# A change to a kernel

A Trainium2 kernel in Tile. Each change is traced through the code before it is run; then its result is given, and at the end why.

## The inputs

From the reference program:

~~~python
D_MODEL = 1024
BATCH = 1
SEQ = 512
DEPTH = 1
DEC_BATCH = 1
DEC_SEQ = 32
PAST_LEN = 128
CHUNK = 64
N_META = 16
D_MIX = D_MODEL
RET_HEADS = 4
RET_DK = 128
RET_DV = 128
MLA_HEADS = 4
MLA_NOPE = 128
MLA_ROPE = 64
MLA_V = 128
MLA_Q_LORA = 256
MLA_KV_LORA = 128
D_FF = 2816
ROPE_BASE = 10000.0
LN_EPS = 1e-5
RMS_EPS = 1e-6
Q_BLOCK = 128
DN_ALPHA = (2 * DEPTH) ** 0.25
DN_BETA = (8 * DEPTH) ** -0.25
OFF_KR = RET_HEADS * RET_DK
OFF_VR = 2 * RET_HEADS * RET_DK
OFF_GR = OFF_VR + RET_HEADS * RET_DV
OFF_CQ = OFF_GR + RET_HEADS * RET_DV
OFF_CKV = OFF_CQ + MLA_Q_LORA
OFF_KPE = OFF_CKV + MLA_KV_LORA
D_IN = OFF_KPE + MLA_ROPE
kernel_name = "hymba_retnet_mla_macaron_deepnorm_stream_step"
_drawn_inputs = setup_inputs
def setup_inputs(seed: int = 0) -> dict:
    key = jax.random.key(seed)
    ks = jax.random.split(key, 23)
    nrm = lambda k, shape, s=1.0: jax.random.normal(k, shape, jnp.float32) * s
    gain = lambda k, n: 1.0 + 0.02 * jax.random.normal(k, (n,), jnp.float32)
    return {
        "x_prompt": nrm(ks[0], (BATCH, SEQ, D_MODEL)),
        "x_sample": nrm(ks[1], (DEC_BATCH, DEC_SEQ, D_MODEL)),
        "cache_mla_ckv": nrm(ks[2], (DEC_BATCH, PAST_LEN, MLA_KV_LORA)),
        "cache_mla_kpe": nrm(ks[3], (DEC_BATCH, PAST_LEN, MLA_ROPE)),
        "state_ret": nrm(ks[4], (DEC_BATCH, RET_HEADS, RET_DK, RET_DV), 0.3),
        "meta_tokens": nrm(ks[5], (N_META, D_MODEL)),
        "ffn1_w_in": nrm(ks[6], (D_MODEL, 2 * D_FF), D_MODEL ** -0.5),
        "ffn1_w_out": nrm(ks[7], (D_FF, D_MODEL), DN_BETA * D_FF ** -0.5),
        "ln1_g": gain(ks[8], D_MODEL),
        "ln1_b": nrm(ks[9], (D_MODEL,), 0.02),
        "w_mix_in": nrm(ks[10], (D_MODEL, D_IN), D_MODEL ** -0.5),
        "ret_gn_g": gain(ks[11], RET_HEADS * RET_DV),
        "mla_q_norm_g": gain(ks[12], MLA_Q_LORA),
        "mla_w_uq": nrm(ks[13], (MLA_Q_LORA, MLA_HEADS * (MLA_NOPE + MLA_ROPE)), MLA_Q_LORA ** -0.5),
        "mla_kv_norm_g": gain(ks[14], MLA_KV_LORA),
        "mla_w_ukv": nrm(ks[15], (MLA_KV_LORA, MLA_HEADS * (MLA_NOPE + MLA_V)), MLA_KV_LORA ** -0.5),
        "w_mix_out": nrm(ks[16], (D_MIX, D_MODEL), DN_BETA * D_MIX ** -0.5),
        "ln2_g": gain(ks[17], D_MODEL),
        "ln2_b": nrm(ks[18], (D_MODEL,), 0.02),
        "ffn2_w_in": nrm(ks[19], (D_MODEL, 2 * D_FF), D_MODEL ** -0.5),
        "ffn2_w_out": nrm(ks[20], (D_FF, D_MODEL), DN_BETA * D_FF ** -0.5),
        "ln3_g": gain(ks[21], D_MODEL),
        "ln3_b": nrm(ks[22], (D_MODEL,), 0.02),
    }
def setup_inputs(seed=0):
    import zlib
    import numpy as np
    out = dict(_drawn_inputs(seed))
    spreads = {}
    factors = {'cache_mla_kpe': 2.852,
     'ret_gn_g': 8.0,
     'mla_q_norm_g': 8.0,
     'mla_kv_norm_g': 2.854,
     'ln2_g': 2.844,
     'ln2_b': 2.862,
     'ln3_g': 2.747,
     'ln3_b': 2.828}
    for name, (base, spread) in spreads.items():
        noise = np.random.default_rng([zlib.crc32(name.encode()), seed]).standard_normal(out[name].shape)
        drawn = base * np.exp(spread * noise) if base else spread * noise
        out[name] = __import__('jax').numpy.asarray(drawn.astype(out[name].dtype))
    for name, factor in factors.items():
        out[name] = (out[name] * factor).astype(out[name].dtype)
    return out
~~~

## The kernel

This version passes the check below. Parts that the changes do not touch are left out, as marked.

~~~python
import math
from contextlib import ExitStack
import numpy as np
import concourse.bass as bass
import concourse.tile as tile
from concourse import mybir
from concourse._compat import with_exitstack
F32 = mybir.dt.float32
F32R = mybir.dt.float32r
I32 = mybir.dt.int32
AF = mybir.ActivationFunctionType
ALU = mybir.AluOpType
AX = mybir.AxisListType
PSUM = bass.MemoryType.PSUM
P = 128
D = 1024
DFF = 2816
NM = 16
SEQ = 512
DEC = 32
PAST = 128
T = NM + SEQ + DEC
TQ = SEQ + DEC
KD = D // P
KF = DFF // P
NH = 4
ALPHA = 2.0 ** 0.25
LN_EPS = 1e-5
RMS_EPS = 1e-6
SC = 192.0 ** -0.5
DKS = 128.0 ** -0.5
NEG = -3.0e38
MAGIC = 1595932665.0
RS0, RS1 = 0.703952253, 2.38924456
# ... lines 35 to 42 stand in the diff
LAT_LANE = 4000.0
LAT_SM, LAT_PK, LAT_R0, LAT_R1, LAT_R2, LAT_R3, LAT_G, LAT_LN = 5000.0, 1500.0, 2500.0, 2500.0, 3000.0, 4500.0, 1500.0, 5500.0
NA = 288
HB = T // 2
HM = NM // 2
# ... lines 48 to 55 stand in the diff
class Weave:
    def __init__(self):
        self.t = 0.0
        self.tasks = []
    def spawn(self, prio, gen, after=0.0):
        self.tasks.append([prio, self.t + after, gen])
    def run(self):
        while self.tasks:
            best, soon = None, None
            for k in self.tasks:
                r = k[1]() if callable(k[1]) else k[1]
                if r is None:
                    continue
                if r <= self.t:
                    if best is None or k[0] < best[0]:
                        best = k
                elif soon is None or r < soon:
                    soon = r
            if best is None:
                assert soon is not None
# ... lines 76 to 83 left out
def trunk(ctx, tc, xa, xb, w1f, w1, w1o, wmix, wuq, wukv, wmo, w2, w2o, lnp, gng, qg, kvg,
          ckvc, kpec, st0, tabs, dmask, kdec, ident_d,
          o_y, o_ckv, o_kpe, o_ps, o_ss):
    nc = tc.nc
    lg = _gamma()
    wv = Weave()
# ... lines 90 to 96 stand in the diff
    pp = ctx.enter_context(tc.tile_pool(name="pp", bufs=8, space=PSUM))
    cnt = [0]
    def nm(s):
        cnt[0] += 1
# ... lines 101 to 108 stand in the diff
        return tmp.tile([P, NA], F32, tag="half", name=nm(s))[:, :n]
    def bank(s="ps"):
        return pp.tile([P, 512], F32, tag="ps", name=nm(s))
    def f32(ap):
        return ap.bitcast(F32)
    def mm(out, lhsT, rhs, start, stop, more=False):
        n = rhs.shape[-1]
        nc.tensor.matmul(out, lhsT, rhs, start=start, stop=stop, skip_group_check=more)
        wv.t += max(110.0, n / 2.4 + 11.7) if rhs.dtype == F32R else max(98.0, n / 0.6 + 8.0)
    def tr(out, in_, idt):
        nc.tensor.transpose(out, in_, idt)
        wv.t += max(58.0, idt.shape[-1] / 1.2)
    def load_raw(src, nb):
# ... lines 122 to 141 stand in the diff
        mm(ps, wh, x[:, 0, cs], start, False, more)
        mm(ps, wh, x[:, 1, cs], False, False, more)
        mm(ps, wl, x[:, 0, cs], False, stop, more)
    def split(x, cs, src, eng=None):
        nc.scalar.copy(x[:, 0, cs], src)
        (eng or nc.vector).tensor_tensor(out=x[:, 1, cs], in0=src, in1=f32(x[:, 0, cs]), op=ALU.subtract)
    xr = [[xp_.tile([P, NA], F32, tag="xr", name=nm("xr")) for _ in range(KD)] for _ in range(2)]
    xs = [[None] * KD, [None] * KD]
    warm = cst.tile([P, P], F32, name="warm")
    nc.vector.memset(warm, 0.0)
    table = cst.tile([P, 2], F32, name="table")
    nc.vector.memset(table, 0.0)
    nc.scalar.copy(table[:, 0:1], table[:, 1:2])
    wps = bank("warm")
# ... lines 156 to 172 stand in the diff
    ones = {}
    for n in (1024, 256, 128):
        ones[n] = cst.tile([P, P], F32, name=f"ones{n}")
        nc.gpsimd.memset(ones[n], 1.0 / n)
    avg = cst.tile([P, P], F32R, name="avg")
    nc.vector.tensor_copy(avg, ones[256])
    one1 = cst.tile([P, P], F32, name="one1")
    nc.gpsimd.memset(one1, 1.0)
    lnt = cst.tile([P, 6, KD], F32, name="lnt")
    nc.sync.dma_start(lnt, lnp)
    for i in range(0, 6, 2):
        nc.vector.tensor_scalar(lnt[:, i], lnt[:, i], RS, None, ALU.mult)
    gn_sb = cst.tile([P, NH], F32, name="gn_sb")
    nc.sync.dma_start(gn_sb, gng)
# ... lines 187 to 213 left out
    class LayerNorm:
        def __init__(self, x, xt, cs, ln_i, eps, scale, wide, sink=None, quick=False):
# ... lines 216 to 224 left out
        def hi(self, m):
            return self.x[m][:, self.cs]
        def part(self, m, ps):
            if self.scaled[m]:
                nc.vector.tensor_tensor(self.hi(m), self.hi(m), ps[:, :self.n], ALU.add)
            else:
                nc.vector.scalar_tensor_tensor(self.hi(m), self.hi(m), self.scale, ps[:, :self.n], ALU.mult, ALU.add)
            self.scaled[m] = True
        def add(self, m, ps):
            n = self.n
            self.part(m, ps)
            self.added += 1
            if self.c is not None:
                self.moments(m)
            elif m == 1:
                self.s = tmp.tile([P, NA], F32R, tag="half", name=nm("lns"))[:, :n]
                nc.vector.tensor_tensor(out=self.s, in0=self.hi(0), in1=self.hi(1), op=ALU.add)
                wv.spawn(1, self.centre(), 4000.0)
        def centre(self):
# ... lines 244 to 251 stand in the diff
                else:
                    nc.vector.scalar_tensor_tensor(self.hi(m), self.hi(m), self.scale, self.c, ALU.mult, ALU.subtract)
                    self.scaled[m] = True
            for m in range(self.added):
                self.moments(m)
# ... lines 257 to 271 stand in the diff
            n = self.n
            mu = bank("lnmu")
            mb = half(n, "lnmb")
            if self.wide:
                mm(mu[:, :n], ones[1024], self.d, True, True)
                st = bank("lnms")
                mm(st[:, :n], ones[1024], self.q, True, True)
                m2, r, ra, rw = [t[:, i, :n] for t in [tp.tile([P, 2, NA], F32, tag="big", name=nm("lnt"))
                                                       for _ in range(2)] for i in range(2)]
                nc.scalar.activation(m2, mu[:, :n], AF.Square)
                nc.scalar.copy(mb, mu[:, :n])
                nc.vector.scalar_tensor_tensor(m2, st[:, :n], self.eps, m2, ALU.add, ALU.subtract)
                rsqrt(m2, r, ra, rw)
            else:
                pt = n // 4
                st = bank("lnst")
# ... lines 288 to 290 left out
                mm(mu[:, :n], ones[1024], self.d, True, True)
                m2 = sm.tile([P, 4], F32, tag="ln_dm", name=nm("lndm"))[:pt]
                nc.scalar.activation(m2, st[:pt, 0:4], AF.Square)
                nc.scalar.copy(mb, mu[:, :n])
                v = sm.tile([P, 4], F32, tag="ln_v", name=nm("lnv"))[:pt]
                nc.vector.scalar_tensor_tensor(v, st[:pt, 4:8], self.eps, m2, ALU.add, ALU.subtract)
                dg = half(n, "lndg")
# ... lines 298 to 304 stand in the diff
                yield 2800.0
                rb = bank("lnr")
                mm(rb[:, :n], one1[:pt, :], dg[:pt, :n], True, True)
                r = rb[:, :n]
            li = self.ln_i
# ... lines 310 to 316 stand in the diff
                        fo = tp.tile([P, 2, NA], F32, tag="big", name=nm("fo"))
                    if m % 3 == 2:
                        nc.vector.tensor_scalar(fo[:, m % 2, :n], self.hi(m), g, b, ALU.mult, ALU.add)
                    else:
                        nc.scalar.activation(fo[:, m % 2, :n], self.hi(m), AF.Identity, bias=b, scale=g)
                    if m % 2:
                        self.sink(m, fo[:, :, :n])
                else:
                    nc.scalar.activation(self.hi(m), self.hi(m), AF.Identity, bias=b, scale=g)
                    self.xt[m] = pair("x")
                    split(self.xt[m], slice(0, n), self.hi(m), nc.gpsimd if m % 2 else nc.vector)
            self.done = wv.t + LAT_LN
# ... lines 329 to 344 stand in the diff
        h = [[None] * KF, [None] * KF]
        ts = {}
        def col(x, k, hf):
            return x[hf][k][:, cs[hf]]
        def sums():
# ... lines 350 to 361 stand in the diff
            return xs[int(name[2]) - 1][b if name[1] == "1" else b + KQ]
        def product(ps, w, name, start=True):
# ... lines 364 to 471 stand in the diff
                j += 1
            yield from out(k0, nk, g == len(GROUPS) - 1)
            k0 += nk
    both = [slice(HM, HM + HB), slice(HM + HB, TW)]
    own = [slice(0, HB), slice(0, HB)]
    live = [slice(HM, HB), slice(0, HQ)]
    live_t = [slice(NM, HM + HB), slice(HM + HB, T)]
    hq = [slice(0, HQ), slice(HQ, TQ)]
    fr = slice(NM, NM + SEQ)
    sa = slice(NM + SEQ, T)
    mix = [[None] * 8, [None] * 8]
    done = {}
    def rope(dst, src_ps, cs, cos, sin, blk):
        n = cs.stop - cs.start
        t = half(n, "rope")
        for a in range(0, P, 2 * blk):
            lo_, hi_ = slice(a, a + blk), slice(a + blk, a + 2 * blk)
            nc.vector.tensor_tensor(t[lo_], src_ps[hi_], sin[hi_, cs], ALU.mult)
            nc.vector.tensor_tensor(t[hi_], src_ps[lo_], sin[lo_, cs], ALU.mult)
        nc.vector.tensor_tensor(dst, src_ps, cos[:, cs], ALU.mult)
        nc.gpsimd.tensor_tensor(out=dst, in0=dst, in1=t, op=ALU.add)
    def wrap(t):
        nc.gpsimd.tensor_copy(t[:, 0:HM], t[:, T:TW])
    def softmax(pr, pieces):
        two = len(pieces) == 2
        mx = sm.tile([P, 2], F32, tag="mx", name=nm("mx"))
        for i, (ps, c) in enumerate(pieces):
# ... lines 499 to 501 left out
        su = sm.tile([P, 2], F32, tag="su", name=nm("su"))
        n = 0
        for i, (ps, c) in enumerate(pieces):
# ... lines 505 to 507 left out
        if two:
            nc.vector.tensor_tensor(su[:, 0:1], su[:, 0:1], su[:, 1:2], ALU.add)
        rc = sm.tile([P, 1], F32, tag="rc", name=nm("rc"))
        nc.vector.reciprocal(rc, su[:, 0:1])
        nc.vector.tensor_scalar(pr[:, :n], pr[:, :n], rc, None, ALU.mult)
    def mixer(lns):
        ckv = big(TW, s="ckv")
        kpe = big(TW, s="kpe")
        cqr = [big(s="cqr") for _ in range(2)]
# ... lines 517 to 523 stand in the diff
        seq += [(wmo, 0), (wmo, 1), (wmo, 2)]
        ahead = []
        def fetch(n):
            while seq and len(ahead) < n:
                t, i = seq.pop(0)
                ahead.append(load_w(t[i], KD))
        rt = [big(TW, s="rt") for _ in range(4)]
        for i in range(4):
            nc.sync.dma_start(rt[i], tabs[i])
        cos1, sin1, cos2, sin2 = rt
        dm_sb = big(4 * P, "dm")
        nc.sync.dma_start(dm_sb, dmask[0])
        qd_sb = big(4 * P, "qd")
        nc.sync.dma_start(qd_sb, dmask[1])
        cc = cst.tile([P, PAST], F32, name="cc")
        nc.sync.dma_start(cc, ckvc)
        kc_pe = cst.tile([P, PAST], F32, name="kc_pe")
# ... lines 541 to 571 stand in the diff
            fetch(1 if len(seq) > 12 else 3 if len(seq) < 4 else 2)
            for hf in range(2):
                ps = bank()
                n = cols[hf].stop - cols[hf].start
                for k in range(KD):
                    mm3(ps[:, :n], w, k, xs[hf][k], cols[hf], k == 0, k == KD - 1)
                    if k % 2:
                        yield 0
                evac(hf, ps[:, :n])
        def latents():
            wk = load_raw(wukv, KD)
            wq = [load_w(wuq[i], 6) for i in range(2)]
            sq = []
            for t in (ckv, cqr[0], cqr[1]):
                s = big(s="sq")
                nc.scalar.activation(s, t[:, :T], AF.Square)
                sq.append(s)
# ... lines 589 to 607 left out
            for i, dg in enumerate(dgs):
                for c0, n in ((0, 4 * pt), (4 * pt, pt)):
                    ps = bank("bc")
                    mm(ps[:, :n], one1[:pt, :], dg[:pt, c0:c0 + n], True, True)
                    cs = slice(c0, c0 + n)
                    if i == 0:
                        nc.vector.scalar_tensor_tensor(ckv[:, cs], ckv[:, cs], kvg_sb, ps[:, :n], ALU.mult, ALU.mult)
                    else:
                        for q in range(2):
                            nc.vector.scalar_tensor_tensor(cqr[q][:, cs], cqr[q][:, cs], qg_sb[:, q:q + 1],
                                                           ps[:, :n], ALU.mult, ALU.mult)
            nc.sync.dma_start(o_ckv, ckv[:, :T])
            cq = [[pair("cq") for _ in range(2)] for _ in range(2)]
            for hf in range(2):
                for i in range(2):
                    split(cq[hf][i], slice(0, HQ), cqr[i][:, NM + hf * HQ:NM + hf * HQ + HQ])
            yield 2000.0
            kn = [big(s="kn") for _ in range(NH)]
            for h in range(NH):
                for hf in range(2):
                    ps = bank()
                    c = slice(hf * HB, hf * HB + HB)
                    mm(ps[:, :HB], wk[:, h * P:h * P + P], ckv[:, c], True, True)
                    nc.scalar.copy(kn[h][:, c], ps[:, :HB])
                    yield 0
# ... lines 633 to 639 stand in the diff
            for m in range(6):
                for hf in range(2):
                    cq_c = slice(NM + hf * HQ, NM + hf * HQ + HQ)
                    ps = bank()
                    for k in range(2):
                        mm3(ps[:, :HQ], wq[k], m, cq[hf][k], slice(0, HQ), k == 0, k == 1)
                    if m < NH:
                        nc.scalar.copy(qn[m][:, hq[hf]], ps[:, :HQ])
                    else:
                        rope(qr[m - NH][:, hq[hf]], ps[:, :HQ], cq_c, cos2, sin2, 32)
                    yield 0
            vt = []
            for a in [ckv[:, 0:NM], ckv[:, sa], cc] + [ckv[:, NM + P * j:NM + P * j + P] for j in range(4)]:
# ... lines 653 to 659 stand in the diff
            vmeta, vnew, vcache, vfr = vt[0], vt[1], vt[2], vt[3:]
            for h in range(NH):
                for hf in range(2):
                    mix[hf][NH + h] = pair("mix")
            yield from sample(qn, qr, kn, kcn, vmeta, vnew, vcache)
            def lane(hs):
                for h in hs:
                    for i in range(4):
                        yield from block(h, i, qn, qr, kn, vmeta, vfr)
                    done["mla", h] = wv.t + 1500.0
            for j, hs in enumerate(LANES[1:]):
                wv.spawn(3, lane(hs), LAT_LANE)
            yield from lane(LANES[0])
        def sample(qn, qr, kn, kcn, vmeta, vnew, vcache):
            ps = bank("sc")
            for h in range(NH):
                a = slice(32 * h, 32 * h + 32)
                pb = slice(64 * (h % 2), 64 * (h % 2) + 64)
# ... lines 678 to 707 left out
        def block(h, i, qn, qr, kn, vmeta, vfr):
            pb = slice(64 * (h % 2), 64 * (h % 2) + 64)
# ... lines 710 to 748 left out
        def retain(h, q, k, vv, gs):
# ... lines 750 to 755 left out
            for c in range(4):
                cs = slice(NM + P * c, NM + P * c + P)
# ... lines 758 to 775 left out
            for c in range(4):
                cs = slice(NM + P * c, NM + P * c + P)
# ... lines 778 to 792 left out
            for c in range(4):
                cs = slice(c * P, c * P + P)
# ... lines 795 to 808 left out
            for c in range(4):
                cs = slice(c * P, c * P + P)
# ... lines 811 to 817 left out
            for c in range(5):
                src, p = (o[:, c * P:c * P + P], P) if c < 4 else (os_, DEC)
# ... lines 820 to 825 left out
            on = big(4 * P, "on")
            for c in range(4):
                nc.vector.tensor_scalar(on[:, c * P:c * P + P], o[:, c * P:c * P + P], mv[:, c, 0:1], r[:, c:c + 1],
                                        ALU.subtract, ALU.mult)
            ons = half(P, "ons")
            nc.vector.tensor_scalar(ons[:DEC], os_, mv[:DEC, 4, 0:1], r[:DEC, 4:5], ALU.subtract, ALU.mult)
            yield LAT_R3
            yield lambda: done.get(("gate", h))
            g = gs[h]
            ont = bank("ont")
            for c in range(4):
                tr(ont[:, c * P:c * P + P], on[:, c * P:c * P + P], ident)
            tr(ex[:, 0:DEC], ons[:DEC], ident[:DEC, :DEC])
            nc.vector.tensor_tensor(g[:, 0:SEQ], g[:, 0:SEQ], ont, ALU.mult)
            nc.vector.tensor_tensor(g[:, SEQ:TQ], g[:, SEQ:TQ], ex[:, 0:DEC], ALU.mult)
            for hf in range(2):
                mix[hf][h] = pair("mix")
# ... lines 843 to 855 stand in the diff
            yield from unit(lambda hf, ps: rope(k[:, both[hf]], ps, both[hf], cos1, sin1, 64))
            wrap(k)
# ... lines 858 to 869 stand in the diff
                    ps = [bank() for _ in range(4)]
                    for i, key in enumerate(order):
                        yield lambda: done.get(key)
                        if i == 5:
                            ws += [load_w(wmo[m], KD, True) for m in range(4, 8)]
                        k = key[1] + (0 if key[0] == "ret" else NH)
                        for u in range(4):
                            mm3(ps[u][:, :HQ], ws[u], k, mix[hf][k], slice(0, HQ), i == 0, i == 7)
                    for u in range(2):
                        lns[hf].add(u, ps[u])
                    for u in range(2, 4):
                        lns[hf].add(u, ps[u])
                else:
                    for m in range(m0, m0 + 4):
                        ps = bank()
                        for k in range(8):
                            mm3(ps[:, :HQ], ws[m], k, mix[hf][k], slice(0, HQ), k == 0, k == 7)
# ... lines 887 to 899 stand in the diff
        ws = yield from mix_out(l2, ahead)
        def sink(hf):
            return lambda m, y: nc.sync.dma_start(o_y[m - 1:m + 1, :, hq[hf]].rearrange("k p n -> p k n"), y)
        l3 = [LayerNorm(xr[hf], None, tail[hf], 2, 4.0 * LN_EPS, 2.0 * ALPHA, WIDE[2 + hf], sink(hf)) for hf in range(2)]
        yield from ffn(lambda k, u: (ws[u], k), lambda i: w2[i], w2o, tail, l3, [l.ready for l in l2])
    wv.spawn(5, program())
    with tc.manual_schedule(engines={mybir.EngineType.PE}):
        wv.run()
def _tables():
    lg = _gamma()
    def ang(d):
        inv = (10000.0 ** (-np.arange(0, d, 2, dtype=np.float32) / np.float32(d))).astype(np.float32)
        meta, rest = np.arange(NM), np.concatenate([np.arange(NM, NM + SEQ), NM + PAST + np.arange(DEC)])
        pos = np.concatenate([meta[HM:], meta[:HM], rest, meta[HM:]]).astype(np.float32)
        return (inv[:, None] * pos[None, :]).astype(np.float32).astype(np.float64)
    a1, a2 = ang(128), ang(64)
    cos1 = np.concatenate([np.cos(a1)] * 2, 0)
    sin1 = np.concatenate([np.sin(a1), -np.sin(a1)], 0)
    cos2 = np.concatenate([np.cos(a2)] * 4, 0)
    sin2 = np.concatenate([np.sin(a2), -np.sin(a2)] * 2, 0)
# ... lines 920 to 927 left out
    for h in range(NH):
        for n, c in enumerate((P, NM, DEC)):
            kd[:c, h, n] = np.exp(lg[h] * (c - 1.0 - i[:c])) * DKS
        kd[:NM, h, 1] = np.roll(kd[:NM, h, 1], HM)
    return tabs, dm.reshape(2, P, NH * P).astype(np.float32), kd.astype(np.float32), np.eye(P, dtype=np.float32)
def _tiles(w):
    k, m = w.shape
    return np.ascontiguousarray(
        w.reshape(k // P, P, m // P, P).transpose(2, 1, 0, 3)).reshape(m // P, P, k // P * P)
def _cols(v):
    return np.ascontiguousarray(v.reshape(-1, P).T)
_OUTS = [("o_y", (KD, P, TQ)), ("o_ckv", (P, T)), ("o_kpe", (64, T)), ("o_ps", (NH, P, P)), ("o_ss", (NH, P, P))]
def kernel(**inp):
    import concourse.bacc as bacc
    from concourse.bass_utils import run_bass_kernel_spmd
    a = {k: np.asarray(v) for k, v in inp.items()}
    meta = a["meta_tokens"]
    xa = np.concatenate([meta[:HM], a["x_prompt"][0], a["x_sample"][0], meta[HM:]], 0)
    def inter(w):
        t = _tiles(w)
# ... lines 948 to 954 stand in the diff
    for h in range(NH):
        for u in range(4):
            cols.append(wm[:, 512 * u + P * h:512 * u + P * h + P])
    wmix = _tiles(np.concatenate(cols, 1))
    uq = a["mla_w_uq"].reshape(2, P, NH, 192)
    wuq = np.ascontiguousarray(np.concatenate(
        [uq[..., :128].reshape(2, P, 512), uq[..., 128:].reshape(2, P, 256)], -1))
    ukv = a["mla_w_ukv"].reshape(P, NH, 2, P)
    wukv = np.ascontiguousarray(ukv.transpose(0, 2, 1, 3)).reshape(P, 2 * NH * P)
    lnp = np.ascontiguousarray(np.stack(
        [_cols(a[n]) for n in ("ln1_g", "ln1_b", "ln2_g", "ln2_b", "ln3_g", "ln3_b")], 1))
    kpt = a["cache_mla_kpe"][0].T
    tabs, dmask, kdec, eye = _tables()
    ins = {
        "xa": np.ascontiguousarray(xt[:, :, :HB]), "xb": np.ascontiguousarray(xt[:, :, HB:]),
        "w1f": w1f, "w1": w1, "w1o": _tiles(a["ffn1_w_out"]), "wmix": wmix,
        "wuq": wuq, "wukv": wukv, "wmo": _tiles(a["w_mix_out"]),
        "w2": inter(a["ffn2_w_in"]), "w2o": _tiles(a["ffn2_w_out"]), "lnp": lnp,
# ... lines 973 to 985 left out
    ckv = np.roll(r["o_ckv"].T[:NM], HM, 0), r["o_ckv"].T[NM:]
    kpe = np.roll(r["o_kpe"].T[:NM], HM, 0), r["o_kpe"].T[NM:]
    ckv, kpe = np.concatenate(ckv, 0), np.concatenate(kpe, 0)
# ... lines 989 to 991 left out
~~~

## The check

Each version is built for the chip and then run in the instruction-level simulator with its race detector on. The run must end, and the outputs must be finite and agree with the reference within bounds. A version can fail by a data race, a semaphore race, a deadlock, NaN or inf, wrong values, a read of memory that it has not written, or a refusal by the build. The simulator fills memory that was never written with NaN and refuses most reads of bytes that still belong to an earlier tile. Tile gives a tile its slot at its first write; tiles of one tag take their slots in the order in which the code first writes them, while other ready work may be reordered; a deadlock over slots is found when the kernel is built.

## Change 1, to the kernel above

~~~diff
--- before.py
+++ after.py
@@ -35,8 +35,8 @@
 RS = -0.375 * RS0
 NBIG = 45
 NHALF = 12
-NPART = 26
-NRAW = 4
+NWK = 12
+NRAW = 5
 NWARM = 9
 WIDE = (False, False, True, False)
 LANES = ((0, 2), (1, 3))
@@ -48,8 +48,8 @@
 TW = T + HM
 HQ = TQ // 2
 KQ = KD // 2
-NFIRST = 4
-GROUPS = (8, 8, 6)
+NCONV = 3
+GROUPS = (8, 6, 8)
 def _gamma():
     lg = np.log(1.0 - np.exp2(-5.0 - np.arange(NH, dtype=np.float32))).astype(np.float32)
     return lg.astype(np.float64)
@@ -90,7 +90,7 @@
     cst = ctx.enter_context(tc.tile_pool(name="cst", bufs=1))
     tp = ctx.enter_context(tc.tile_pool(name="tp", bufs=NBIG))
     wp = ctx.enter_context(tc.tile_pool(name="wp", bufs=NRAW))
-    wk = ctx.enter_context(tc.tile_pool(name="wk", bufs=NPART))
+    wk = ctx.enter_context(tc.tile_pool(name="wk", bufs=NWK))
     xp_ = ctx.enter_context(tc.tile_pool(name="xp", bufs=2 * KD))
     tmp = ctx.enter_context(tc.tile_pool(name="tmp", bufs=NHALF))
     sm = ctx.enter_context(tc.tile_pool(name="sm", bufs=4))
@@ -101,8 +101,8 @@
         return f"{s}_{cnt[0]}"
     def big(n=T, s="t"):
         return tp.tile([P, 2 * NA], F32, tag="big", name=nm(s))[:, :n]
-    def part(dt=F32, s="w"):
-        return wk.tile([P, 4 * P], dt, tag="part", name=nm(s))
+    def wide(dt=F32R, s="w"):
+        return wk.tile([P, 8 * P], dt, tag="wide", name=nm(s))
     def pair(s="t"):
         return tp.tile([P, 2, NA], F32R, tag="big", name=nm(s))
     def half(n=NA, s="h"):
@@ -122,20 +122,20 @@
         raw = wp.tile([P, 8 * P], F32, tag="wr", name=nm("wr"))
         nc.sync.dma_start(raw[:, :nb * P], src)
         return raw
-    def rounded(src, n=4 * P, early=False):
-        hi, lo = [tp.tile([P, 2 * NA], F32R, tag="big", name=nm(s)) if early else part(F32R, s) for s in ("wh", "wl")]
-        nc.scalar.copy(hi[:, :n], src)
-        nc.vector.tensor_tensor(out=lo[:, :n], in0=src, in1=f32(hi[:, :n]), op=ALU.subtract)
+    def rounded(src, hi, lo):
+        nc.scalar.copy(hi, src)
+        nc.vector.tensor_tensor(out=lo, in0=src, in1=f32(hi), op=ALU.subtract)
         return hi, lo
-    def load_w(src, nb, early=False):
+    def load_w(src, nb, small=False):
         raw = load_raw(src, nb)
-        ts = []
-        for c in range(0, nb, 4):
-            n = min(4, nb - c) * P
-            ts.append(rounded(raw[:, c * P:c * P + n], n, early))
+        w, ts = (4, []) if small else (8, [])
+        for c in range(0, nb, w):
+            n = min(w, nb - c) * P
+            hi, lo = [tp.tile([P, 2 * NA], F32R, tag="big", name=nm(s)) if small else wide(s=s) for s in ("wh", "wl")]
+            ts.append(rounded(raw[:, c * P:c * P + n], hi[:, :n], lo[:, :n]))
         def get(b):
-            c = slice(b % 4 * P, b % 4 * P + P)
-            return ts[b // 4][0][:, c], ts[b // 4][1][:, c]
+            c = slice(b % w * P, b % w * P + P)
+            return ts[b // w][0][:, c], ts[b // w][1][:, c]
         return get
     def mm3(ps, w, b, x, cs, start, stop, more=False):
         wh, wl = w(b)
@@ -156,17 +156,23 @@
     for _ in range(NWARM):
         nc.tensor.matmul(wps[:, :P], warm, warm, start=True, stop=True)
     first = []
+    nf = 2 * NCONV * P
     for k in range(KD):
-        raw = big(4 * P, "w0")
+        raw = wp.tile([P, 8 * P], F32, tag="wr", name=nm("wr"))[:, :nf]
         tc.keep_in_program_order(nc.sync.dma_start(raw, w1f[k]))
         tc.keep_in_program_order(nc.sync.dma_start(xr[0][k][:, :HB], xa[k]))
         xs[0][k] = pair("x")
         split(xs[0][k], slice(0, HB), xr[0][k][:, :HB], nc.gpsimd if k % 2 else nc.vector)
-        first.append(rounded(raw, early=True))
+        if k < 6:
+            hi, lo = wide(s="wh")[:, :nf], wide(s="wl")[:, :nf]
+            first.append([rounded(raw, hi, lo)])
+        else:
+            first.append([rounded(raw[:, c:c + nf // 2], *[tp.tile([P, 2 * NA], F32R, tag="big", name=nm(i))[:, :nf // 2]
+                                                           for i in ("wh", "wl")]) for c in (0, nf // 2)])
     for k in range(KD):
         last_in = tc.keep_in_program_order(nc.sync.dma_start(xr[1][k][:, :HB], xb[k]))
         xs[1][k] = pair("x")
-        split(xs[1][k], slice(0, HB), xr[1][k][:, :HB], nc.gpsimd)
+        split(xs[1][k], slice(0, HB), xr[1][k][:, :HB], nc.vector if k % 2 else nc.gpsimd)
     ctx.enter_context(tc.issue_after(last_in.ins))
     ident = cst.tile([P, P], F32, name="ident")
     nc.sync.dma_start(ident, ident_d)
@@ -244,8 +250,7 @@
             n = self.n
             ps = bank("lnc")
             mm(ps[:, :n], avg, self.s, True, True)
-            self.c = half(n, "lnc")
-            nc.scalar.copy(self.c, ps[:, :n])
+            self.c = ps[:, :n]
             for m in range(8):
                 if self.scaled[m]:
                     nc.vector.tensor_tensor(self.hi(m), self.hi(m), self.c, ALU.subtract)
@@ -257,15 +262,17 @@
             yield 0
         def moments(self, m):
             n = self.n
-            self.sq[m] = half(n, "lnsq")
+            self.sq[m] = bank("lnsq")[:, :n]
             nc.scalar.activation(self.sq[m], self.hi(m), AF.Square)
+            if m == 0:
+                self.q = half(n, "lnq")
+                nc.vector.tensor_copy(self.q, self.sq[0])
+                return
             if m == 1:
-                self.d, self.q = half(n, "lnd"), half(n, "lnq")
-            if m:
-                first = m == 1
-                for i, (acc, part) in enumerate(((self.d, self.hi), (self.q, lambda i: self.sq[i]))):
-                    e = nc.vector if m == 7 or self.quick and i == 0 else nc.gpsimd
-                    e.tensor_tensor(out=acc, in0=part(0) if first else acc, in1=part(m), op=ALU.add)
+                self.d = half(n, "lnd")
+            (nc.vector if m == 7 or self.quick else nc.gpsimd).tensor_tensor(
+                out=self.d, in0=self.hi(0) if m == 1 else self.d, in1=self.hi(m), op=ALU.add)
+            nc.vector.tensor_tensor(out=self.q, in0=self.q, in1=self.sq[m], op=ALU.add)
             if m == 7:
                 wv.spawn(0, self.finish(), 1500.0)
         def finish(self):
@@ -298,7 +305,7 @@
                 last = diag(dg, rsqrt_small(v, pt, 4), pt, 4, 1.0)
                 with tc.issue_after(last.ins):
                     for m in range(3):
-                        nc.vector.tensor_tensor(self.hi(m), self.hi(m), mb, ALU.subtract)
+                        nc.vector.tensor_tensor(self.hi(m), self.hi(m), mu[:, :n], ALU.subtract)
             for m in range(3, 8):
                 nc.gpsimd.tensor_tensor(out=self.hi(m), in0=self.hi(m), in1=mb, op=ALU.subtract)
             if not self.wide:
@@ -310,7 +317,7 @@
             for m in range(8):
                 g, b = lnt[:, 2 * li, m:m + 1], lnt[:, 2 * li + 1, m:m + 1]
                 if m < 3 and self.wide:
-                    nc.vector.tensor_tensor(self.hi(m), self.hi(m), mb, ALU.subtract)
+                    nc.vector.tensor_tensor(self.hi(m), self.hi(m), mu[:, :n], ALU.subtract)
                 (nc.gpsimd if self.sink and self.wide and m > 5 else nc.vector).tensor_tensor(out=self.hi(m), in0=self.hi(m), in1=r, op=ALU.mult)
                 if self.sink:
                     if m % 2 == 0:
@@ -329,16 +336,24 @@
             yield 0
         def ready(self):
             return self.done
-    def quads(j, wi):
-        g, u = load_raw(wi(2 * j), KD), load_raw(wi(2 * j + 1), KD)
-        a11, a12, a21, a22 = g[:, :4 * P], g[:, 4 * P:], u[:, :4 * P], u[:, 4 * P:]
-        s1, s2, s4 = part(s="s1"), part(s="s2"), part(s="s4")
-        e = nc.gpsimd
-        e.tensor_tensor(out=s1, in0=a21, in1=a22, op=ALU.add)
-        e.tensor_tensor(out=s2, in0=s1, in1=a11, op=ALU.subtract)
-        e.tensor_tensor(out=a21, in0=a11, in1=a21, op=ALU.subtract)
-        e.tensor_tensor(out=s4, in0=a12, in1=s2, op=ALU.subtract)
-        return a11, a12, {"s1": s1, "s2": s2, "s3": a21, "s4": s4, "a22": a22}
+    def quads(src):
+        g, u, e = load_raw(src[0], KD), load_raw(src[1], KD), wp.tile([P, 8 * P], F32, tag="wr", name=nm("ws"))
+        l, r = slice(0, 4 * P), slice(4 * P, 8 * P)
+        f = {}
+        def put(t, *names):
+            hi, lo = rounded(t, wide(s="wh"), wide(s="wl"))
+            for name, c in zip(names, (l, r)):
+                f[name] = hi[:, c], lo[:, c]
+        put(g, "a11", "a12")
+        nc.gpsimd.tensor_tensor(out=e[:, r], in0=u[:, l], in1=u[:, r], op=ALU.add)
+        nc.gpsimd.tensor_tensor(out=e[:, l], in0=e[:, r], in1=g[:, l], op=ALU.subtract)
+        put(e, "s2", "s1")
+        nc.gpsimd.tensor_tensor(out=u[:, l], in0=g[:, l], in1=u[:, l], op=ALU.subtract)
+        put(u, "s3", "a22")
+        nc.vector.tensor_tensor(out=g[:, r], in0=g[:, r], in1=e[:, l], op=ALU.subtract)
+        t = wide(s="s4")
+        f["s4"] = rounded(g[:, r], t[:, l], t[:, r])
+        return f
     def ffn(first, wi, wo, cs, lns, ready=(None, None)):
         n = cs[0].stop - cs[0].start
         s_ = slice(0, n)
@@ -350,12 +365,12 @@
             for b in range(KQ):
                 b11, b21, b12, b22 = col(xr, b, 0), col(xr, b + KQ, 0), col(xr, b, 1), col(xr, b + KQ, 1)
                 t1, t2, t3, t4 = [half(n, "ts") for _ in range(4)]
-                for t, x, y, e in ((t1, b12, b11, nc.gpsimd), (t3, b22, b12, nc.vector), (t2, b22, t1, nc.gpsimd),
+                for t, x, y, e in ((t1, b12, b11, nc.vector), (t2, b22, t1, nc.vector), (t3, b22, b12, nc.vector),
                                    (t4, b21, t2, nc.vector)):
                     e.tensor_tensor(out=t, in0=x, in1=y, op=ALU.subtract)
-                for name, t, e in (("t1", t1, nc.vector), ("t3", t3, nc.gpsimd), ("t2", t2, nc.vector), ("t4", t4, nc.gpsimd)):
+                for name, t in (("t2", t2), ("t1", t1), ("t3", t3), ("t4", t4)):
                     ts[name, b] = pair("ts")
-                    split(ts[name, b], s_, t, e)
+                    split(ts[name, b], s_, t)
         def right(name, b):
             if name[0] == "t":
                 return ts[name, b]
@@ -364,108 +379,75 @@
             for b in range(KQ):
                 c = slice(b * P, b * P + P)
                 mm3(ps[:, :n], lambda _: (w[0][:, c], w[1][:, c]), 0, right(name, b), s_, start and b == 0, b == KQ - 1, not start)
-        def keep(hf, j, sil, up):
-            nc.vector.tensor_tensor(sil, sil, up, ALU.mult)
+        def keep(hf, j, gate, up):
+            nc.scalar.activation(gate, gate, AF.Silu)
+            nc.vector.tensor_tensor(gate, gate, up, ALU.mult)
             h[hf][j] = pair("h")
-            split(h[hf][j], s_, sil, nc.gpsimd)
-        def silu(ps):
-            t = half(n, "sil")
-            nc.scalar.activation(t, ps, AF.Silu)
-            return t
-        def rest(j, t1, sil0, p2, f):
-            w = {i: rounded(f[i]) for i in ("s2", "s1", "s3", "s4")}
-            pb = bank()
-            product(pb, w["s2"], "t2")
-            nc.vector.tensor_tensor(t1, t1, pb[:, :n], ALU.add)
-            yield 0
-            pc = bank()
-            product(pc, w["s1"], "t1")
-            y5 = half(n, "y5")
-            nc.vector.tensor_tensor(y5, t1, pc[:, :n], ALU.add)
-            yield 0
-            pd = bank()
-            product(pd, w["s3"], "t3")
-            c22 = half(n, "c22")
-            nc.vector.tensor_tensor(c22, y5, pd[:, :n], ALU.add)
-            yield 0
-            pe = bank()
-            product(pe, w["s4"], "b22")
-            nc.vector.tensor_tensor(y5, y5, pe[:, :n], ALU.add)
-            nc.scalar.activation(y5, y5, AF.Silu)
-            keep(1, j, y5, c22)
-            yield 0
-            if sil0 is None:
-                sil0 = p2()
-                yield 0
-            product(pd, rounded(f["a22"]), "t4", False)
-            nc.vector.tensor_tensor(t1, t1, pd[:, :n], ALU.add)
-            keep(0, j, sil0, t1)
-            yield 0
-        def early():
-            if ready[0]:
-                yield ready[0]
-            ps = [bank() for _ in range(4)]
-            t1 = {}
-            for k in range(KD):
-                for u in range(4):
-                    w, b = first(k, u)
-                    mm3(ps[u][:, :n], w, b, xs[0][k], s_, k == 0, k == KD - 1 or u > 1 and k == KQ - 1, u > 1 and k >= KQ)
-                yield 0
-                if k == KQ - 1:
-                    for u in (2, 3):
-                        t1[u - 1] = big(NA, "t1")[:, :n]
-                        nc.scalar.copy(t1[u - 1], ps[u][:, :n])
-            sil0 = {u - 1: silu(ps[u][:, :n]) for u in (2, 3)}
-            sil = silu(ps[0][:, :n])
-            keep(0, 0, sil, ps[1][:, :n])
-            if ready[1]:
-                yield ready[1]
-            sums()
-            ps = [bank() for _ in range(2)]
-            for k in range(KD):
-                for u in range(2):
-                    w, b = first(k, u)
-                    mm3(ps[u][:, :n], w, b, xs[1][k], s_, k == 0, k == KD - 1)
-                yield 0
-            sil = silu(ps[0][:, :n])
-            keep(1, 0, sil, ps[1][:, :n])
-            for j in (1, 2):
-                yield from rest(j, t1[j], sil0[j], None, quads(j, wi)[2])
+            split(h[hf][j], s_, gate)
+        def conventional():
+            for hf in range(2):
+                if ready[hf]:
+                    yield ready[hf]
+                if hf == 1:
+                    sums()
+                for us in (range(4), range(4, 2 * NCONV)):
+                    ps = {u: bank()[:, :n] for u in us}
+                    for k in range(KD):
+                        for u in us:
+                            w, b = first(k, u)
+                            mm3(ps[u], w, b, xs[hf][k], s_, k == 0, k == KD - 1)
+                        yield 0
+                    for u in us[::2]:
+                        keep(hf, u // 2, ps[u], ps[u + 1])
         def column(j):
-            a11, a12, f = quads(j, wi)
-            pa = bank()
-            product(pa, rounded(a11), "b11")
-            t1 = half(n, "t1")
-            nc.scalar.copy(t1, pa[:, :n])
-            yield 0
-            w2 = rounded(a12)
-            def p2():
-                product(pa, w2, "b21", False)
-                return silu(pa[:, :n])
-            yield from rest(j, t1, None, p2, f)
+            f = quads((wi(2 * j), wi(2 * j + 1)))
+            pa, pb, pc, pd, pe = [bank()[:, :n] for _ in range(5)]
+            t, y, up = half(n, "t"), half(n, "y"), half(n, "up")
+            product(pa, f["a11"], "b11")
+            nc.scalar.copy(t, pa)
+            yield 0
+            product(pb, f["s2"], "t2")
+            nc.vector.tensor_tensor(t, t, pb, ALU.add)
+            yield 0
+            product(pa, f["a12"], "b21", False)
+            yield 0
+            product(pc, f["s1"], "t1")
+            nc.vector.tensor_tensor(y, t, pc, ALU.add)
+            yield 0
+            product(pd, f["s3"], "t3")
+            nc.vector.tensor_tensor(up, y, pd, ALU.add)
+            yield 0
+            product(pe, f["s4"], "b22")
+            nc.vector.tensor_tensor(pe, y, pe, ALU.add)
+            keep(1, j, pe, up)
+            yield 0
+            product(pd, f["a22"], "t4", False)
+            nc.vector.tensor_tensor(t, t, pd, ALU.add)
+            keep(0, j, pa, t)
+            yield 0
         def out(k0, nk, last):
             def load(m):
                 return load_w(wo[m, :, k0 * P:(k0 + nk) * P], nk)
-            def products(ps, w, hf):
+            def products(m, w, hf):
+                ps = bank()
                 for k in range(nk):
                     mm3(ps[:, :n], w, k, h[hf][k0 + k], s_, k == 0, k == nk - 1)
                     if k % 4 == 3:
                         yield 0
-            add = (lambda l: l.add) if last else (lambda l: l.part)
-            for m in range(6 if last else 8):
+                (lns[hf].add if last else lns[hf].part)(m, ps)
+            both = range(2 if last else 8)
+            for m in both:
                 w = load(m)
                 for hf in range(2):
-                    ps = bank()
-                    yield from products(ps, w, hf)
-                    add(lns[hf])(m, ps)
-            if last:
-                for hf in range(2):
-                    for m in (6, 7):
-                        ps = bank()
-                        yield from products(ps, load(m), hf)
-                        lns[hf].add(m, ps)
-        yield from early()
-        j, k0 = 3, 0
+                    yield from products(m, w, hf)
+            ws = {}
+            for hf in range(2):
+                for m in range(len(both), 8):
+                    if hf == 0:
+                        ws[m] = load(m)
+                    yield from products(m, ws[m], hf)
+        yield from conventional()
+        j, k0 = NCONV, 0
         for g, nk in enumerate(GROUPS):
             while j < k0 + nk:
                 yield from column(j)
@@ -517,7 +499,7 @@
         for t in cqr:
             nc.gpsimd.memset(t[:, 0:NM], 1.0)
         ws = [load_w(wmix[0], KD)]
-        units = [("gate", 0), ("gate", 1), ("qkv", 0), ("qkv", 1), ("qkv", 2), ("qkv", 3), ("gate", 2), ("gate", 3)]
+        units = [("qkv", 0), ("qkv", 1), ("qkv", 2), ("qkv", 3), ("gate", 2), ("gate", 3)]
         seq = []
         for name, h in units:
             seq += [(wmix, 4 + 4 * h + u) for u in (range(3) if name == "qkv" else [3])]
@@ -541,31 +523,23 @@
         nc.sync.dma_start(kc_pe, kpec)
         s0 = big(NH * P, "s0")
         nc.sync.dma_start(s0, st0)
-        for hf in range(2):
-            yield lns[hf].ready
-            n, cs = own[hf].stop, both[hf]
-            ps = [bank() for _ in range(4)]
-            for g in ([0], [1], [2], [3]) if hf == 0 else ([0, 1], [2, 3]):
-                if len(ws) < 4:
-                    ws.append(load_w(wmix[len(ws)], KD))
-                for k in range(KD):
-                    for u in g:
-                        c = live[hf] if u > 1 else own[hf]
-                        mm3(ps[u][:, :c.stop - c.start], ws[u], k, xs[hf][k], c, k == 0, k == KD - 1)
-                    if k % 4 == 3:
-                        yield 0
-                if 0 in g:
-                    nc.scalar.copy(ckv[:, cs], ps[0][:, :n])
-                if 1 in g:
-                    rope(kpe[:, cs], ps[1][:, :n], cs, cos2, sin2, 32)
-                for u in g:
-                    if u > 1:
-                        nc.scalar.copy(cqr[u - 2][:, live_t[hf]], ps[u][:, :HQ])
-                if hf and 0 in g:
+        gs = [None] * NH
+        for h in range(2):
+            gs[h] = big(TQ, "g")
+        def latent(u, hf, ps):
+            if u == 0:
+                nc.scalar.copy(ckv[:, both[hf]], ps)
+                if hf:
                     wrap(ckv)
-                    fetch(2)
-        wrap(kpe)
-        nc.sync.dma_start(o_kpe, kpe[0:64, :T])
+            elif u == 1:
+                rope(kpe[:, both[hf]], ps, both[hf], cos2, sin2, 32)
+                if hf:
+                    wrap(kpe)
+                    nc.sync.dma_start(o_kpe, kpe[0:64, :T])
+            elif u < 4:
+                nc.scalar.copy(cqr[u - 2][:, live_t[hf]], ps)
+            else:
+                nc.scalar.activation(gs[u - 4][:, hq[hf]], ps, AF.Silu)
         def unit(evac, cols=own):
             fetch(2)
             w = ahead.pop(0)
@@ -633,7 +607,9 @@
             pc = bank()
             for h in range(NH):
                 mm(pc[:, h * P:h * P + P], wk[:, h * P:h * P + P], cc, True, True)
-            kcn = part(s="kcn")
+            vs = [wide(F32, "vt") for _ in range(4)]
+            vs = [t[:, c:c + 4 * P] for t in vs for c in (0, 4 * P)]
+            kcn = vs.pop()
             nc.scalar.copy(kcn, pc)
             qn = [big(TQ, "qn") for _ in range(NH)]
             qr = [big(TQ, "qr") for _ in range(2)]
@@ -653,7 +629,7 @@
                 m = a.shape[1]
                 ps = bank()
                 mm(ps[:m, :], a, wk[:, NH * P:], True, True)
-                vv = part(s="vt")
+                vv = vs[len(vt)]
                 nc.scalar.copy(vv[:m], ps[:m, :])
                 vt.append(vv)
                 yield 0
@@ -843,13 +819,13 @@
                 split(mix[hf][h], slice(0, HQ), g[:, hq[hf]])
             done["ret", h] = wv.t + 2500.0
             yield 0
-        wv.spawn(2, latents())
-        gs = [None] * NH
+        def gated(h):
+            nc.gpsimd.tensor_scalar(out=gs[h], in0=gs[h], scalar1=gn_sb[:, h:h + 1], scalar2=RS, op0=ALU.mult, op1=ALU.mult)
+            done["gate", h] = wv.t + LAT_G
         def gate(h):
-            gs[h] = g = big(TQ, "g")
-            yield from unit(lambda hf, ps: nc.scalar.activation(g[:, hq[hf]], ps, AF.Silu), live)
-            nc.gpsimd.tensor_scalar(out=g, in0=g, scalar1=gn_sb[:, h:h + 1], scalar2=RS, op0=ALU.mult, op1=ALU.mult)
-            done["gate", h] = wv.t + LAT_G
+            gs[h] = big(TQ, "g")
+            yield from unit(lambda hf, ps: nc.scalar.activation(gs[h][:, hq[hf]], ps, AF.Silu), live)
+            gated(h)
         def qkv(h):
             q, k, vv = big(s="q"), big(TW, s="k"), big(TW, s="v")
             yield from unit(lambda hf, ps: rope(q[:, live_t[hf]], ps, live_t[hf], cos1, sin1, 64), live)
@@ -858,12 +834,29 @@
             yield from unit(lambda hf, ps: nc.scalar.copy(vv[:, both[hf]], ps))
             wrap(vv)
             wv.spawn(1, retain(h, q, k, vv, gs))
+        for hf in range(2):
+            yield lns[hf].ready
+            for u in range(6):
+                c = live[hf] if u > 1 else own[hf]
+                if hf == 0 and u:
+                    ws.append(load_w(wmix[u] if u < 4 else wmix[4 * u - 9], KD))
+                ps = bank()[:, :c.stop - c.start]
+                for k in range(KD):
+                    mm3(ps, ws[u], k, xs[hf][k], c, k == 0, k == KD - 1)
+                    if k % 4 == 3:
+                        yield 0
+                latent(u, hf, ps)
+                if hf and u == 3:
+                    wv.spawn(2, latents())
+        for h in range(2):
+            gated(h)
         for name, h in units:
             yield from (qkv(h) if name == "qkv" else gate(h))
         return ahead
     def mix_out(lns, ahead):
         order = [("ret", 0), ("ret", 1), ("ret", 2), ("mla", 0), ("mla", 1), ("mla", 2), ("mla", 3), ("ret", 3)]
         ws = ahead + [load_w(wmo[m], KD) for m in range(len(ahead), 4)]
+        w2s = []
         for hf in range(2):
             for m0 in (0, 4):
                 if m0 == 0 and hf == 0:
@@ -887,13 +880,17 @@
                             if k % 4 == 3:
                                 yield 0
                         lns[hf].add(m, ps)
-        return [load_w(w2[m], KD, True) for m in (0, 1, 2, 4)]
+                        if hf and m0 == 0 or m == 7:
+                            w2s.append(load_w(w2[len(w2s)], KD))
+        return w2s
     def program():
         tail = [slice(HM, HB), slice(0, HQ)]
         l1 = [LayerNorm(xr[hf], xs[hf], own[hf], 0, 4.0 * LN_EPS, 2.0 * ALPHA, WIDE[0]) for hf in range(2)]
         def first1(k, u):
-            c = slice(u * P, u * P + P)
-            return lambda b: (first[k][0][:, c], first[k][1][:, c]), 0
+            n = 2 * NCONV // len(first[k])
+            c = slice(u % n * P, u % n * P + P)
+            hi, lo = first[k][u // n]
+            return lambda b: (hi[:, c], lo[:, c]), 0
         yield from ffn(first1, lambda i: w1[i], w1o, own, l1)
         ahead = yield from mixer(l1)
         l2 = [LayerNorm(xr[hf], xs[hf], tail[hf], 1, LN_EPS, ALPHA, WIDE[1], None, True) for hf in range(2)]
@@ -948,7 +945,8 @@
         return np.ascontiguousarray(t.reshape(2, KF, P, D).transpose(1, 0, 2, 3)).reshape(2 * KF, P, D)
     xt = xa.T.reshape(KD, P, T)
     w1 = inter(a["ffn1_w_in"])
-    w1f = np.ascontiguousarray(w1[[0, 1, 2, 4]].reshape(4, P, KD, P).transpose(2, 1, 0, 3)).reshape(KD, P, 4 * P)
+    nf = 2 * NCONV
+    w1f = np.ascontiguousarray(w1[:nf].reshape(nf, P, KD, P).transpose(2, 1, 0, 3)).reshape(KD, P, nf * P)
     wm = a["w_mix_in"]
     kp = wm[:, 2432:2496]
     cols = [wm[:, 2304:2432], kp, kp, wm[:, 2048:2304]]
~~~

### Trace

1. The hunks in order.
 - Constants: pool `wk` becomes 12 slots of 8*P fp32 (tag `wide`), `wp` 5 slots, `NCONV` 3, `GROUPS` (8, 6, 8).
 - `part` becomes `wide`; `rounded` takes its destinations; `load_w` keeps whole rows unless `small`.
 - Prologue: `raw` moves to tag `wr`; k<6 writes 12 `wide`, k=6,7 write 8 `big`.
 - LayerNorm: `self.c` and `self.sq[m]` become PSUM banks; some subtractions read `mu` from PSUM.
 - `quads`, `sums`, `keep`, `conventional`, `column`, `out` are rewritten; Silu now runs in place on PSUM.
 - Mixer: six units over `ws`, `latents` spawned at hf=1, u==3; V tiles are halves of four `wide`.
 - `mix_out` gathers `w2s`; `first1` and `w1f` follow the six-block layout.

2. Space. Before: 26*2048 + 4*4096 = 53248 + 16384 = 69632 bytes. After: 12*4096 + 5*4096 = 49152 + 20480 = 69632. The pools are equal in bytes.

3. Prologue indices. `nf` = 768, and `w1f` is `[KD, P, 768]` from `w1[:6]`. For k=0, `len(first[k])` is 1, n=6, and u=5 reads columns 640:768 of `hi`. For k=7 the length is 2, n=3, and u=5 gives `first[7][1]`, columns 256:384. The slice `[:, :384]` fits in 576. Every read block is written.

4. `big` count in ffn1. Is 45 exceeded? xs 16 + split weights 8 + `h[0][0..2]` 3 + `ts` 16 = 43. `keep(1,0)` and `keep(1,1)` give 45, and `keep(1,2)` would be the 46th. Before it, the last matmuls of hf=1 have read the eight weight tiles of k=6,7, and none of those matmuls needs the new tile, so eight slots return. In the columns, `b12` is never a right operand, so `xs[1][0..3]` are dead: 12 + 16 + 16 = 44 at a group of 8.

5. `wide` count.
 - One column: `put` three times gives 6, plus `s4`, so 7 of 12.
 - Last `out`: m=2..7 keep `ws[m]`, 12 live; m=0,1 were consumed earlier.
 - Mixer: `ws` of six is 12. `latents` starts after hf=1, u=3, when at least `ws[0]` and `ws[1]` have no reader left, so `wq` (4) fits.
 - Later: the current unit plus two ahead is 6, with `wq` 4 and the `kcn` tile 1, so 11. The other three V tiles are first written after the `wq` loop. Then 8 + 4 = 12 with three ahead.
 - `mix_out`: loads happen at hf=0 m=7, hf=1 m=0..3, and hf=1 m=7, six in all. Each m=0..3 at hf=1 frees a `ws`, and the last state is six pairs, 12.
 No wait on a later release appears.

6. `quads` algebra. `e[:, r]` = a21+a22 = s1; `e[:, l]` = s1−a11 = s2; `put(e, "s2", "s1")` matches l, r. `u[:, l]` = a11−a21 = s3 after s1 has read a21. `g[:, r]` = a12−s2 = s4 after `put(g, ...)` has rounded a12. The old formulas are reproduced.

7. `column`. `t` = pa, `t` += pb, `y` = t+pc, `up` = y+pd, `pe` = y+pe, later `t` += pd after `product(pd, f["a22"], "t4", False)`. Accumulating `pa` and `pd` further uses start=False in their own banks. Does an engine write disturb the bits? `pa` is only read before its second product, and PSUM's bits change by TensorE alone. `keep(1, j, pe, up)` has `up` from `half`, in SBUF; `keep(0, j, pa, t)` has `t` in SBUF. Each vector multiply has one PSUM input.

8. LayerNorm operands. `tensor_tensor(out=self.q, in0=self.q, in1=self.sq[m])`: q is SBUF, copied from `sq[0]` at m==0; one PSUM input. `tensor_tensor(self.hi(m), self.hi(m), self.c, ...)`: one PSUM input. The GpSimd add for `self.d` reads `hi` and `self.d`, both in SBUF, and the GpSimd subtraction still uses `mb` in SBUF. No Pool instruction touches PSUM.

9. `conventional`. `ps = {u: bank()[:, :n] for u in us}` puts all of them in PSUM. First trip hf=0, us=range(4): `keep(hf, u // 2, ps[u], ps[u + 1])` with u=0 passes gate=`ps[0]`, up=`ps[1]`. Inside, `nc.scalar.activation(gate, gate, AF.Silu)` writes Silu back to `ps[0]`, still PSUM. Then `nc.vector.tensor_tensor(gate, gate, up, ALU.mult)` has in0=`ps[0]` and in1=`ps[1]`, both PSUM. Does any line move one of them to SBUF? The removed code did: `silu` wrote to `half(n, "sil")`, and `keep(0, 0, sil, ps[1][:, :n])` had one PSUM input. The new code has no such copy.

10. The Trainium skill's PSUM page states that a VectorE instruction may take at most one tensor input from PSUM, and that with two the second is read as zeros without an error. The multiply is not one of its exceptions (pointer scalars and the match pairs). It occurs at u=0, 2, 4, both halves and both ffn calls: 12 instructions. On the chip, `h[hf][0..2]` would be zero, losing 3 of 22 hidden blocks. Whether the builder rejects the operand pair or the run yields the zeros is not decided by a printed line.

11. Remaining places. `wmix[4 * u - 9]` is 7 and 11 for u=4, 5, the gate tiles of heads 0 and 1; `seq` drops exactly those. `wrap(ckv)` runs at hf=1, u=0, before `latents`. `gated(h)` runs after both halves of `gs[h]` are written. `w2s[u]` with `b=k` reads six blocks in gate, up order. The V halves are seven after `vs.pop()`, and `vt` needs seven.

12. Weighing. Slots, algebra and indices close. The one rule broken is the two-PSUM-input multiply in `keep` from `conventional`, certain on every schedule. An operand check would meet it while the instructions are traced, before any simulation. Failing such a check, the values are wrong. The forecast is a refusal by the build, with wrong values next, and some chance remains that neither build nor simulator holds to the rule.

Verdict before the run: the build refuses it (chance of passing: 33 in 100).

### Result

The version was refused by the build.

~~~text
AssertionError: tensor_tensor: in0 and in1 cannot both be in PSUM; an instruction reads at most one non-scalar input from PSUM (copy one to SBUF first)
  line 894, in program: yield from ffn(first1, lambda i: w1[i], w1o, own, l1)
  line 449, in ffn: yield from conventional()
  line 401, in conventional: keep(hf, u // 2, ps[u], ps[u + 1])
  line 384, in keep: nc.vector.tensor_tensor(gate, gate, up, ALU.mult)
~~~

## Trying a fix

Steps 9 and 10 found this fault: the message's `in0` and `in1` are `gate` = `ps[0]` and `up` = `ps[1]`, met at line 384 through the call at line 401. A repair must bring `up` into SBUF in `conventional`; `column` already does so.

~~~diff
--- before.py
+++ after.py
@@ -399,5 +399,7 @@
                         yield 0
                     for u in us[::2]:
-                        keep(hf, u // 2, ps[u], ps[u + 1])
+                        up = half(n, "up")
+                        nc.scalar.copy(up, ps[u + 1])
+                        keep(hf, u // 2, ps[u], up)
         def column(j):
             f = quads((wi(2 * j), wi(2 * j + 1)))
~~~

The multiply now reads `gate` from PSUM and `up` from SBUF, as in `column`, and the fp32 copy keeps the values. One more `half` tile lives only from the copy to the multiply, with no yield between. The two LayerNorms hold at most about ten of the 12 slots, so it should fit. The main risk is a fault that the refusal hid, likely a slot deadlock in the mixer, where `wide` reaches 12 of 12, or in the 45 `big` slots. Chance of passing: 72 in 100.

The patched version deadlocked.

~~~text
DeadlockException: Deadlock detected!
Tile wh_954_6138 (needed by I-6140, InstTensorCopy from kernel.py::126) is waiting for a slot of tag 'wide' of pool 'wk' (bufs=12); all of that tag's slots are held by vt_773_5291, vt_774_5292, vt_775_5293, vt_776_5294, wh_837_5612, wh_861_5716, wh_864_5722, wh_922_5966, wl_838_5613, wl_862_5717, wl_865_5723, wl_923_5967.
Tile wr_1091_6841 (needed by I-6842, InstDMACopy from kernel.py::123) is waiting for a slot of tag 'wr' of pool 'wp' (bufs=5); all of that tag's slots are held by wr_1037_6500, wr_1063_6659, wr_1073_6737, wr_953_6136, wr_977_6250.
[cut]
~~~

### A second try, on top of the first

The first fault is gone; a deadlock that it hid now shows. The message has `wh_954` waiting for `wide` and `wr_1091` for `wr`; it is cut, so the first blocked tag is not shown. `wh_861` and `wh_864` are likely the fourth unit's double fetch, `wh_837` its own weight. Its matmuls precede `wh_954`, so something earlier blocks them, likely `big`. The change put `gate` 0 and 1 before `units`, so `qkv(0)` interleaves with `latents` sooner. Live then: `xs` 16, `kpe`, two tables, `dm`, `qd`, `s0`, `gs` 2, `kn`, `qn` and `qr` 10, about six `mix`: 40. One head's `q`, `k`, `v`, the next `q` and retention temporaries pass 45. A repair can start the units later; equal-byte pools leave little space for slots.

~~~diff
--- before.py
+++ after.py
@@ -641,4 +641,5 @@
                     mix[hf][NH + h] = pair("mix")
             yield from sample(qn, qr, kn, kcn, vmeta, vnew, vcache)
+            done["sample"] = wv.t
             def lane(hs):
                 for h in hs:
@@ -853,4 +854,5 @@
         for h in range(2):
             gated(h)
+        yield lambda: done.get("sample")
         for name, h in units:
             yield from (qkv(h) if name == "qkv" else gate(h))
~~~

The units now begin once `sample` has been traced, when `cq`, `ckv`, `cos2` and `sin2` have no later reader, and the lanes get further before `q`, `k` and `v` of a second head are written. `latents` needs nothing from the units, so the new wait cannot stall the weave. The count is an estimate over left-out lines: the lanes and `retain` may still pass 45 `big` slots, or the blocked tag may be `half` or `ps`. Chance of passing: 42 in 100.

The patched version passed the check.

The run confirms that the two patches together pass; the patched version was not run on a chip. It does not show that `big` was the blocked tag: that rests on left-out lines of `block` and `retain`. The wait on `done["sample"]` likely orders more than needed, since on PE it gives up every interleaving of the six units' matmuls with `sample` and with the part of `latents` before it. The first try said that a repair must bring `up` into SBUF; that is too strict, since either of the two inputs may be the one moved, and the code before the change moved the gate.

## Why change 1 failed

The rule is that a VectorE instruction takes at most one tensor input from PSUM; the Trainium skill's PSUM page states it, and the builder holds to it. Before the change, `silu` wrote into `half(n, "sil")`, which kept one input of `nc.vector.tensor_tensor(sil, sil, up, ALU.mult)` in SBUF.

The second fault is one of slots. The tiles of one tag take their slots in the order in which the code writes them, so a tile whose slot can come free only through work that stands behind it never gets one. Before the change, the units for `gate` 0 and 1 ran after `wv.spawn(2, latents())` and filled its waits; now the half of that work for `hf == 0` precedes the spawn, only `u` = 4 and 5 of `hf == 1` follow it, and `qkv(0)` moves up. The second patch changes only the order in which the weave writes the work, and no pool size. Its success fits a fault of too many live tiles, but does not name the tag.

On a chip. The build refuses this version, so no program exists and nothing reaches a chip.

The trace in hindsight. The forecast of a refusal by the build was right. Steps 9 and 10 decided it, and their count of 12 multiplies holds: three columns, two halves, two calls of `ffn`. The equal pool bytes (69632), the 44 and 46 of `big` in `ffn`, and the gate tiles 7 and 11 also recount correctly.

Step 10 left open whether the builder rejects the pair; the message settles that it does. The refusal hid a deadlock over slots. Step 4 counted `big` in `ffn` only, and step 5 counted `wide` in the mixer without following how the weave interleaves `latents`, the lanes, `retain` and the units. No step counted the slots of `half` or the eight banks of `ps`, though the change moves LayerNorm and Silu tiles into those banks. Step 12's summary that the slots close was therefore too wide. The patched version passed once the units waited for `sample`; which tag blocked first stays open.

To carry over. When an intermediate moves from an SBUF tile into a PSUM bank, check at every call site that each VectorE instruction with two tensor inputs that reads it still has the other one in SBUF; one helper can be legal from one caller and not from another. When a change also moves the start of interleaved tasks, recount the live tiles of every tag over all tasks that can overlap, also for tags whose pool did not change.
